# A change to a kernel

A Trainium2 kernel in Tile. Each change is traced through the code before it is run; then its result is given, and at the end why.

## The inputs

From the reference program:

~~~python
D_MODEL = 1024
BATCH = 1
SEQ = 512
DEPTH = 2
N_A = DEPTH // 2
N_B = DEPTH - N_A
EPS = 1e-6
D_FF = ((8 * D_MODEL + 3 * 256 - 1) // (3 * 256)) * 256
SSM_EXPAND = 2
D_INNER = SSM_EXPAND * D_MODEL
SSM_HEADDIM = 64
SSM_HEADS = D_INNER // SSM_HEADDIM
SSM_STATE = 128
SSM_GROUPS = 4
SSM_HPG = SSM_HEADS // SSM_GROUPS
CONV_W = 4
SSD_CHUNK = 256
D_XBC = D_INNER + 2 * SSM_GROUPS * SSM_STATE
D_SSM_IN = D_INNER + D_XBC + SSM_HEADS
NSA_HEADS = 16
NSA_KV_HEADS = 4
NSA_GROUP = NSA_HEADS // NSA_KV_HEADS
NSA_HEAD_DIM = 64
CMP_BLOCK = 32
CMP_STRIDE = 16
CMP_HIDDEN = 256
SEL_BLOCK = 64
N_SEL = 16
WINDOW = 512
Q_BLOCK = 128
N_BRANCH = 3
D_NSA_Q = NSA_HEADS * NSA_HEAD_DIM + NSA_HEADS * N_BRANCH
D_KV = 6 * NSA_KV_HEADS * NSA_HEAD_DIM
ROPE_THETA = 500000.0
ROT_DIMS = NSA_HEAD_DIM // 4
kernel_name = "yoco_mamba2_nsa_hybrid"
~~~

The reference program's inputs, by name, type and shape:

~~~text
x: float32 [1, 512, 1024]
c: float32 [1, 1024]
mod_w: float32 [2, 1024, 6144]
mod_b: float32 [2, 6144]
norm_pre_mix: float32 [2, 1024]
norm_post_mix: float32 [2, 1024]
norm_pre_ffn: float32 [2, 1024]
norm_post_ffn: float32 [2, 1024]
ffn_w_in: float32 [2, 1024, 5632]
ffn_w_out: float32 [2, 2816, 1024]
ssm_w_in: float32 [1, 1024, 5152]
ssm_conv_w: float32 [1, 4, 3072]
ssm_conv_b: float32 [1, 3072]
ssm_dt_bias: float32 [1, 32]
ssm_a_log: float32 [1, 32]
ssm_d: float32 [1, 32]
ssm_norm: float32 [1, 2048]
ssm_w_out: float32 [1, 2048, 1024]
kv_norm: float32 [1024]
kv_mod_w: float32 [1024, 2048]
kv_mod_b: float32 [2048]
w_kv: float32 [1024, 1536]
cmp_pos_k: float32 [32, 64]
cmp_w1_k: float32 [2048, 256]
cmp_w2_k: float32 [256, 64]
cmp_pos_v: float32 [32, 64]
cmp_w1_v: float32 [2048, 256]
cmp_w2_v: float32 [256, 64]
nsa_w_q: float32 [1, 1024, 1072]
nsa_w_o: float32 [1, 1024, 1024]
~~~

## The kernel

This version passes the check below. Parts that the changes do not touch are left out, as marked.

~~~python
from contextlib import ExitStack
import numpy as np
import concourse.bass as bass
import concourse.tile as tile
from concourse import mybir
from concourse._compat import with_exitstack
F32 = mybir.dt.float32
F32R = mybir.dt.float32r
BF16 = mybir.dt.bfloat16
I32 = mybir.dt.int32
AF = mybir.ActivationFunctionType
OP = mybir.AluOpType
AX = mybir.AxisListType
P = 128
S = 512
D = 1024
DFF = 2816
KD = D // P
KF = DFF // P
DI = 2048
KI = DI // P
EPS = 1e-6
NEG = -1.0e30
N_ACC = 2
MODS_SSM = (0, 0, 0, 4, 8)
MODS_FFN = (3, 4)
MODS_BEHIND = (40, 41, 42)
PLAIN = 5
FULL = [slice(0, S)]
HALVES = [slice(0, S // 2), slice(S // 2, S)]
def run(steps):
    for _ in steps:
        pass
class Weights:
    def __init__(self, kern, dram, start=0):
        self.kern, self.dram = kern, dram
        self.unit, self.skip, self.left = start // 8, start % 8, 0
        self.queue = []
    def prefetch(self):
        self.queue.append(self.kern.split_unit(self.dram[self.unit]))
        self.unit += 1
    def next(self, count=1):
        if self.left == 0:
            if not self.queue:
                self.prefetch()
            self.hi, self.lo = self.queue.pop(0)
            self.left, self.skip = 8 - self.skip, 0
        i = 8 - self.left
        self.left -= count
        assert self.left >= 0
        return (self.hi[:, i * P:(i + count) * P], self.lo[:, i * P:(i + count) * P])
    def held(self):
        assert self.left == 0
        hi, lo = self.kern.split_unit(self.dram[self.unit], held=True)
        self.unit += 1
        return [(hi[:, i * P:(i + 1) * P], lo[:, i * P:(i + 1) * P]) for i in range(8)]
class Late:
    def __init__(self, kern):
        self.kern, self.flat, self.made = kern, [], {}
    def add(self, x):
        self.flat.append(x)
    def __len__(self):
        return len(self.flat)
    def __getitem__(self, k):
        if k not in self.made:
            m = self.kern.big(dt=F32R)
            self.kern.split(m[:, 0], m[:, 1], self.flat[k])
            self.made[k] = (m[:, 0], m[:, 1])
        return self.made[k]
class Kernel:
    def __init__(self, ctx, tc, a):
        self.tc, self.nc, self.a = tc, tc.nc, a
        pool = lambda name, bufs=1, **kw: ctx.enter_context(tc.tile_pool(name=name, bufs=bufs, **kw))
        self.const = pool("const")
        self.rawp = pool("rawp", 4)
        self.wp = pool("wp", 6)
        self.t2 = pool("t2", 8)
        self.b4 = pool("b4", 33)
        self.small = pool("small", 2)
        self.psum = pool("psum", 3, space=bass.MemoryType.PSUM)
        self.dram = pool("dram", 1, space=bass.MemoryType.DRAM)
    def acc(self):
        return self.psum.tile([P, 512], F32, name="acc", bufs=N_ACC)
    def seg(self):
        return self.psum.tile([P, 512], F32, name="seg", bufs=6 - N_ACC)
    def banks(self, n, i=0):
        if n == 2:
            return [self.acc(), self.acc()] if i == 0 else [self.seg(), self.seg()]
        return [self.acc() for _ in range(min(n, N_ACC))] + [self.seg() for _ in range(n - N_ACC)]
    def mi(self):
        return self.psum.tile([P, 512], F32, name="mi", bufs=2)
    def tmp(self, shape=(P, 512), dt=F32):
        return self.t2.tile(list(shape), dt, name="t2")
    def big(self, shape=(P, 2, 512), dt=F32):
        return self.b4.tile(list(shape), dt, name="b4")
    def split(self, hi, lo, src, bias=None):
        nc = self.nc
        if bias is None:
            nc.scalar.activation(hi, src, AF.Copy)
            nc.vector.tensor_tensor(out=lo, in0=src, in1=hi.bitcast(F32), op=OP.subtract)
        else:
            nc.scalar.activation(hi, src, AF.Identity, bias=bias)
            nc.vector.scalar_tensor_tensor(out=lo, in0=src, scalar=bias, in1=hi.bitcast(F32),
                                           op0=OP.add, op1=OP.subtract)
    def split_unit(self, dram, held=False):
        nc = self.nc
        raw = self.rawp.tile([P, 1024], F32, name="raw")
        nc.sync.dma_start(raw, dram)
        if held:
            hi, lo = self.big((P, 1024), F32R), self.big((P, 1024), F32R)
        else:
            hi, lo = (self.wp.tile([P, 1024], F32R, name="w") for _ in range(2))
        self.split(hi, lo, raw)
        return hi, lo
    def mm3(self, ps, wh, wl, xh, xl, start, stop, more=False):
        nc = self.nc
        nc.tensor.matmul(ps, wh, xh, start=start, stop=False, skip_group_check=more)
        nc.tensor.matmul(ps, wh, xl, start=False, stop=False, skip_group_check=more)
        nc.tensor.matmul(ps, wl, xh, start=False, stop=stop, skip_group_check=more)
    def linear(self, weights, x, ps=None):
        ps = self.acc() if ps is None else ps
        for k, (xh, xl) in enumerate(x):
            wh, wl = weights.next()
            self.mm3(ps, wh, wl, xh, xl, k == 0, k == len(x) - 1)
        return ps
    def product(self, ps, x, w, start):
        for k in range(4):
            ks = slice(k * P, (k + 1) * P)
            self.mm3(ps, w[:, 0, ks], w[:, 1, ks], x[k][0], x[k][1], start and k == 0, k == 3, more=True)
    def factors(self, h, x, ks):
        nc = self.nc
# ... lines 132 to 135 left out
        for name, k0, sl in (("11", 0, HALVES[0]), ("21", 0, HALVES[1]), ("22", 4, HALVES[1]), ("12", 4, HALVES[0])):
            u[name] = self.tmp((P, 2, 256))
            for k, (hi, lo) in enumerate(part(k0, sl)):
                nc.vector.tensor_tensor(out=u[name][:, k], in0=hi.bitcast(F32), in1=lo.bitcast(F32), op=OP.add)
        s1, s2, s3 = (self.tmp((P, 2, 256)) for _ in range(3))
# ... lines 141 to 144 left out
        def done(name, s):
            t = self.big((P, 2, 2, 256), F32R)
            self.split(t[:, 0], t[:, 1], s)
            x.setdefault(name, []).extend((t[:, 0, k], t[:, 1, k]) for k in range(2))
# ... lines 149 to 153 left out
    def rights(self, dram, i):
        nc = self.nc
        xr, yr = (self.rawp.tile([P, 1024], F32, name="raw") for _ in range(2))
# ... lines 157 to 159 left out
        t1, t2, t3, t4 = (self.st.tile([P, 512], F32, name="st") for _ in range(4))
# ... lines 161 to 168 left out
    def seven(self, dram, units, x, done, first):
        nc = self.nc
        late = None
        for i in list(units) + [None]:
            if i is not None:
# ... lines 174 to 176 left out
                b1, b2, b3 = one[:, 0:256], two[:, 0:256], two[:, 256:512]
                self.product(b1, x["a11"], w["b11"](), True)
                nc.scalar.activation(pa[:, 0:256], b1, AF.Copy)
                self.product(b3, x["a12"], w["b21"](), True)
                nc.vector.tensor_tensor(out=pa[:, 0:256], in0=pa[:, 0:256], in1=b3, op=OP.add)
            if late is not None:
                j, lw, l1, l2, la, lb = late
                self.product(l1, x["s4"], lw["b22"](), False)
                self.product(l2, x["a22"], lw["t4"](), False)
                nc.vector.tensor_tensor(out=la[:, 256:512], in0=la[:, 256:512], in1=l2, op=OP.add)
                done(j, la, lb, l1)
                late = None
            if i is not None:
                self.product(b1, x["s2"], w["t2"](), False)
                nc.scalar.activation(pa[:, 256:512], b1, AF.Copy)
                self.product(b2, x["s3"], w["t3"](), True)
                self.product(b1, x["s1"], w["t1"](), False)
                nc.scalar.activation(pb, b1, AF.Copy)
                nc.vector.tensor_tensor(out=pb, in0=pb, in1=b2, op=OP.add)
                late = (i, w, b1, b2, pa, pb)
    def split_half(self, src):
        w = self.wp.tile([P, 2, 512], F32R, name="w")
        self.split(w[:, 0], w[:, 1], src)
        return w
    def linear_start(self, weights, x, count, parts):
        pss = self.banks(count)
        ws = [weights.held() for _ in range(count)]
        for sl in parts:
            for ps, w in zip(pss, ws):
                for k, (xh, xl) in enumerate(x):
                    self.mm3(ps[:, sl], w[k][0], w[k][1], xh[:, sl], xl[:, sl], k == 0, k == len(x) - 1)
        return pss
    def mod(self, n, behind=False):
        nc = self.nc
        raw = self.rawp.tile([P, 1024], F32, name="raw")
        nc.sync.dma_start(raw, self.a["mod"][n])
        i = nc.vector.scalar_tensor_tensor(out=raw, in0=raw, scalar=1.0, in1=self.cs, op0=OP.mult, op1=OP.mult,
                                           accum_out=self.modc[:, n:n + 1])
        if behind:
            self.tc.keep_in_program_order(i)
        nc.vector.tensor_tensor(out=self.modc[:, n:n + 1], in0=self.modc[:, n:n + 1],
                                in1=self.col("mod_b", n), op=OP.add)
    def mod_cols(self, first):
        return self.modc[:, first:first + KD]
    def col(self, name, i=0, n=1):
        o = VEC[name][0] + i
        return self.vec[:, o:o + n]
    def scale_cols(self, gain, mod0, plus):
        o = self.const.tile([P, KD], F32, name=f"sc_{gain[0]}_{gain[1]}")
        self.nc.vector.scalar_tensor_tensor(out=o, in0=self.mod_cols(mod0), scalar=float(plus),
                                            in1=self.col(gain[0], gain[1], KD), op0=OP.add, op1=OP.mult)
        return o
    def rsqrt(self, sums, n):
        nc = self.nc
        w = sums.shape[-1]
        v = self.small.tile([P, 4], F32, name="v")[:, 0:w]
        nc.vector.tensor_scalar(v, sums, -0.5 / n, -0.5 * EPS, op0=OP.mult, op1=OP.add)
        y0 = self.small.tile([P, 4], I32, name="y0")[:, 0:w]
        nc.vector.tensor_scalar(y0, v.bitcast(I32), -0.5, 519526879.0, op0=OP.mult, op1=OP.add)
        y = y0.bitcast(F32)
        t = self.small.tile([P, 4], F32, name="t")[:, 0:w]
        for i in range(3):
# ... lines 239 to 244 left out
            y2 = self.small.tile([P, 4], F32, name="y2")[:, 0:w]
# ... lines 246 to 248 left out
    def rstd(self, sums, n):
        nc = self.nc
        ps = self.mi()
        for t in range(4):
            nc.tensor.matmul(ps[:, t:t + 1], sums[:, t * P:(t + 1) * P], self.ones[:, 0:1], start=True, stop=True)
        y = self.rsqrt(ps[:, 0:4], n)
        ps = self.mi()
        for t in range(4):
            nc.tensor.transpose(ps[:, t * P:(t + 1) * P], y[:, t:t + 1].to_broadcast([P, P]), self.ident)
        return ps
    def unit_rows(self, x, out):
        nc = self.nc
        n = len(x)
        s = self.small.tile([P, 4], F32, name="sx", bufs=4)[:, 0:n]
# ... lines 263 to 274 left out
    def turned(self, xn, k, count=1):
        ps = self.mi()
        n = len(xn)
        for j in range(count):
            for t in range(n):
                at = (j * n + t) * P
                self.nc.tensor.transpose(ps[:, at:at + P], xn[t][:, (k + j) * P:(k + j + 1) * P], self.ident)
        return [ps[:, j * n * P:(j + 1) * n * P] for j in range(count)]
    def modulate(self, h, src, scale, shift, k, sl):
        nc = self.nc
        u = self.tmp((P, sl.stop - sl.start))
        if k % 2:
            nc.vector.tensor_scalar(u, src, scale[:, k:k + 1], shift[:, k:k + 1], op0=OP.mult, op1=OP.add)
        else:
            nc.scalar.activation(u, src, AF.Identity, scale=scale[:, k:k + 1], bias=shift[:, k:k + 1])
        self.split(h[k][0][:, sl], h[k][1][:, sl], u)
    def rows(self, cols):
        nc = self.nc
        o = self.big((P, D))
        for i in range(2):
            ps = self.mi()
            for j in range(4):
                nc.tensor.transpose(ps[:, j * P:(j + 1) * P], cols[:, 4 * i + j:4 * i + j + 1].to_broadcast([P, P]),
                                    self.ident)
            nc.scalar.activation(o[:, i * 512:(i + 1) * 512], ps, AF.Copy)
        return o
    def pairs(self, n):
        out = []
        for _ in range(n):
            t = self.big(dt=F32R)
            out.append((t[:, 0], t[:, 1]))
        return out
    def mm3_rows(self, ps, x, t, wh, wl, start, stop):
        nc = self.nc
        ts = slice(t * P, (t + 1) * P)
        nc.tensor.matmul(ps, x[0][:, ts], wh, start=start, stop=False)
        nc.tensor.matmul(ps, x[0][:, ts], wl, start=False, stop=False)
        nc.tensor.matmul(ps, x[1][:, ts], wh, start=False, stop=stop)
    def project_out(self, dram, x, x_src, gain, x_dst, first=None, after=None, mods=(), held=(), nk=None, at=None):
        nc = self.nc
        nk = nk or len(x)
        row = self.rows(gain)
        sq = self.small.tile([P, 2, 4], F32, name="sq")
        yg = [None] * 4
        def evacuate(ps, t, c):
            junk = self.tmp()
            nc.scalar.activation(junk, ps, AF.Square, accum_out=sq[:, c, t:t + 1])
            if yg[t] is None:
                yg[t] = self.big((P, D))
            cs = slice(512 * c, 512 * c + 512)
            nc.vector.tensor_tensor(out=yg[t][:, cs], in0=ps, in1=row[:, cs], op=OP.mult)
        cols = [0, 1]
        if first is not None:
# ... lines 328 to 330 left out
            for k in range(nk):
                wh, wl = weights.next(4)
                if at is not None and k in at:
                    at[k]()
                for t in range(4):
                    self.mm3_rows(pss[t], x[k], t, wh, wl, k == 0, k == nk - 1)
# ... lines 337 to 342 left out
        for i in range(2):
            if first is not None:
                weights = Weights(self, dram, 4 * nk)
            elif i == 0:
                held += [self.split_unit(dram[k], held=True) for k in range(len(held), nk)]
            ts = [2 * i, 2 * i + 1]
            pss = self.banks(2, i) if first is not None else self.banks(4, i)
            apart = nk if held else 6
            kept = []
            for k in range(nk):
                for ci, c in enumerate(cols):
                    if held:
                        wh, wl = (w[:, 512 * c:512 * c + 512] for w in held[k])
                    else:
                        wh, wl = weights.next(4)
                    if k >= nk - apart:
                        kept.append((k, ci, wh, wl))
                        continue
                    for t in ts:
                        self.mm3_rows(pss[2 * ci + t - ts[0]], x[k], t, wh, wl, k == 0, k == nk - 1)
            for t in ts:
                for k, ci, wh, wl in kept:
                    self.mm3_rows(pss[2 * ci + t - ts[0]], x[k], t, wh, wl, k == 0, k == nk - 1)
                for ci, c in enumerate(cols):
                    evacuate(pss[2 * ci + t - ts[0]], t, c)
            for part in ([t] for t in ts) if after is None else [ts]:
                lo, hi = part[0], part[-1] + 1
                s = self.small.tile([P, 2], F32, name="s")[:, 0:hi - lo]
                nc.vector.tensor_tensor(out=s, in0=sq[:, 0, lo:hi], in1=sq[:, 1, lo:hi], op=OP.add)
                rs = self.rsqrt(s, D)
                for t in part:
                    for cs in [slice(0, D)] if after is not None else [slice(0, 512), slice(512, D)]:
                        nc.vector.scalar_tensor_tensor(out=xin[t][:, cs], in0=yg[t][:, cs], scalar=rs[:, t - lo:t - lo + 1],
                                                       in1=xin[t][:, cs], op0=OP.mult, op1=OP.add)
# ... lines 377 to 381 left out
    def constants(self, places, name):
        t = self.big((P, sum(n for _, n in places.values())))
        self.nc.sync.dma_start(t, self.a[name])
        return lambda key: t[:, places[key][0]:places[key][0] + places[key][1]]
    def load_x(self, src):
        out = []
        for t in range(4):
            out.append(self.big((P, D)))
            self.nc.sync.dma_start(out[t], src[t])
        return out
    def x_scratch(self, name):
        return self.dram.tile([4, P, D], F32, name=name)
    def run(self, out):
        nc = self.nc
        a = self.a
        self.vec = self.const.tile([P, NVEC], F32, name="vec")
        self.modc = self.const.tile([P, 112], F32, name="modc")
        self.ident = self.const.tile([P, P], F32, name="ident")
        self.identb = self.const.tile([P, P], BF16, name="identb")
        self.ones = self.const.tile([P, P], F32, name="ones")
        crow = self.rawp.tile([P, D], F32, name="raw")[0:1]
# ... lines 403 to 407 left out
        nc.gpsimd.memset(self.ones, 1.0)
        nc.vector.tensor_copy(out=self.identb, in_=self.ident)
        for i in range(2):
            ps = self.mi()
            nc.tensor.matmul(ps, self.ones[0:1, :], crow[:, i * 512:(i + 1) * 512], start=True, stop=True)
            nc.scalar.activation(self.cs[:, i * 512:(i + 1) * 512], ps, AF.Silu)
        xa, xb, xc = (self.x_scratch(n) for n in ("xa", "xb", "xc"))
# ... lines 415 to 418 left out
    def before(self, gain, mod0, keep=None):
        h, scales = [], []
        def after(xn, sl):
            if not h:
                h.extend(self.pairs(KD))
                scales.append(self.scale_cols(gain, mod0 + 8, 1.0))
            scale = scales[0]
            for k in range(0, KD, 2):
                src = self.turned(xn, k, 2)
                for j in range(2):
                    self.modulate(h, src[j], scale, self.mod_cols(mod0), k + j, sl)
                    if keep is not None:
                        self.nc.scalar.activation(keep[k + j][:, sl], src[j], AF.Copy)
        return h, after
    def ffn(self, i, h, x_src, x_dst):
# ... lines 434 to 441 left out
        for f in range(KF):
# ... lines 443 to 447 left out
            self.split(m[:, 0], m[:, 1], s)
            mid.append((m[:, 0], m[:, 1]))
            if f >= start:
                for j in mods[(f - start) * each:(f - start + 1) * each]:
# ... lines 452 to 456 left out
        h, after = self.before(("kv_norm", 0), 96, keep)
        self.project_out(self.a["ffn_out0"], mid, x_src, gain, x_dst, first, after)
        return h, keep
    def ffn_seven(self, win, h, pss, x_src, x_dst):
# ... lines 461 to 463 left out
        def tile(f):
            if f % 2 == 0:
                flat.append(self.big())
            return flat[f // 2][:, f % 2]
        def start(f, pa, pb):
            s = self.tmp()
            nc.scalar.activation(s, pa, AF.Silu)
            m = tile(f)
            nc.vector.tensor_tensor(out=m, in0=s, in1=pb, op=OP.mult)
            mid.add(m)
        es = ExitStack()
        self.st = es.enter_context(self.tc.tile_pool(name="seven", bufs=5))
# ... lines 476 to 499 left out
        def done(i, a, b, b1):
            nc.scalar.activation(a, a, AF.Silu)
            m = tile(i // 2)
            nc.vector.tensor_tensor(out=m[:, 0:256], in0=a[:, 0:256], in1=b1, op=OP.mult)
            nc.vector.tensor_tensor(out=m[:, 256:512], in0=a[:, 256:512], in1=b, op=OP.mult)
            mid.add(m)
# ... lines 506 to 509 left out
    def conv(self, ps, j):
        nc = self.nc
        t = self.tmp()
        nc.scalar.activation(t, ps, AF.Identity, scale=self.col("conv_w", 3 * 24 + j), bias=self.col("conv_b", j))
        for i in (1, 2, 3):
            nc.vector.scalar_tensor_tensor(out=t[:, i:S], in0=ps[:, 0:S - i], scalar=self.col("conv_w", (3 - i) * 24 + j),
                                           in1=t[:, i:S], op0=OP.mult, op1=OP.add)
        return t
    def steps(self, ps, c):
# ... lines 519 to 539 left out
        dt = self.keep.tile([P, 4, 32], F32, name="dt")
        nc.vector.scalar_tensor_tensor(out=dt.rearrange("p b h -> p (b h)"), in0=p, scalar=2.0, in1=m,
                                       op0=OP.mult, op1=OP.add)
        al = self.keep.tile([P, 32], F32, name="al")
# ... lines 544 to 553 left out
        yield
        self.tc.keep_in_program_order(nc.tensor.matmul(v[:, 0:4:2], tri, da[:, 0:4:2], start=True, stop=True))
        nc.tensor.matmul(v[:, 1:4:2], tri, da[:, 1:4:2], start=True, stop=False)
        nc.tensor.matmul(v[:, 1:4:2], self.ones, da[:, 0:4:2], start=False, stop=True)
        nc.tensor.matmul(last, self.ones, da[:, 0], start=True, stop=False)
        nc.tensor.matmul(last, self.ones, da[:, 1], start=False, stop=True)
        acs = self.tmp((P, 4, 32))
        nc.vector.tensor_copy(out=acs, in_=v)
        self.nacs = self.keep.tile([P, 4, 32], F32, name="nacs")
        nc.vector.tensor_scalar(self.nacs, acs, -1.0, None, op0=OP.mult)
        self.tdt = self.keep.tile([P, 2, 32], F32, name="tdt")
# ... lines 565 to 569 left out
        for b in range(4):
            nc.tensor.transpose(pt[0:32, b * P:(b + 1) * P], acs[:, b], self.ident)
        at = self.tmp((32, 512))
        nc.scalar.activation(at, pt[0:32, :], AF.Copy)
        self.acsd = self.dram.tile([32, S], F32, name="acsd")
        nc.sync.dma_start(self.acsd, at)
        self.dt = dt
    def mamba(self, x, x_src, x_dst):
        nc = self.nc
        with ExitStack() as es:
            self.keep = es.enter_context(self.tc.tile_pool(name="ssm", bufs=1))
# ... lines 581 to 585 left out
            scale = self.const.tile([P, KD], F32, name="sc_first")
            pss = self.banks(6)
            for k in range(KD):
                self.mod(k)
# ... lines 590 to 597 left out
            def split_two(g, i):
                for u in yn[g][2 * i:2 * i + 2]:
                    m = self.big(dt=F32R)
                    self.split(m[:, 0], m[:, 1], u)
                    xo.append((m[:, 0], m[:, 1]))
            mods = range(16, 24)
            for g in range(4):
# ... lines 605 to 608 left out
                if g == 0:
                    with self.tc.manual_schedule(engines={mybir.EngineType.Activation}):
# ... lines 611 to 618 left out
                        w.prefetch()
                        ts.append(self.conv(self.linear(w, h), tiles[5]))
                        for i in range(6):
                            nc.scalar.activation(u[i], ts[i], AF.Silu)
                        z = [self.big(), self.big()]
                        w.prefetch()
                        zs.append(self.gate(w, h, z[0][:, 0]))
                        w.prefetch()
                        run(steps)
                        zs.append(self.gate(w, h, z[0][:, 1], self.seg()))
                        zs.append(self.gate(w, h, z[1][:, 0], self.seg()))
                else:
                    for i in range(6):
# ... lines 632 to 639 left out
                out, end = self.ssd(g, u[0], u[1], u[2:], w, h, c, zs, 2 if g < 3 else 0)
                yn.append(out)
                ends.append(end)
            def last():
                split_two(3, 0)
                split_two(3, 1)
            gain = self.scale_cols(("post_mix", 0), 16, 0.0)
            h, after = self.before(("pre_ffn", 0), 24)
            self.project_out(self.a["ssm_out"], xo, x_src, gain, x_dst, self.banks(4), after, range(24, 40), nk=KI,
                             at={2: ends.pop(), 6: last})
        return h
    def gate(self, w, h, out, ps=None):
        ps = self.linear(w, h, ps)
        self.nc.scalar.activation(out, ps, AF.Silu)
        return out
    def exponents(self, hd, c):
        nc = self.nc
        e = self.big((P, 768))
        nc.sync.dma_start(e[:, 0:512], self.acsd[hd:hd + 1, :].to_broadcast([P, 512]))
        v = e[:, 0:512].rearrange("p (k b l) -> p k b l", k=2, b=2)
        mask = c("mask_t")[:, None, :].to_broadcast([P, 2, P])
        nc.gpsimd.tensor_tensor(out=e[:, 512:768].rearrange("p (k l) -> p k l", k=2), in0=v[:, :, 1], in1=mask,
                                op=OP.add)
        nc.gpsimd.tensor_tensor(out=v[:, :, 0], in0=v[:, :, 0], in1=mask, op=OP.add)
        return e
    def ssd(self, g, bt, ct, xs, w, h, c, zs, ahead):
# ... lines 666 to 674 left out
        for k in range(2):
            nc.tensor.matmul(ps[:, k * 256:(k + 1) * 256], bt[:, k * 256:k * 256 + P], ct[:, k * 256:(k + 1) * 256],
                             start=True, stop=True)
        nc.scalar.activation(cb[:, 0:512], ps, AF.Copy)
        ps = self.mi()
        for k in range(2):
            nc.tensor.matmul(ps[:, k * P:(k + 1) * P], bt[:, k * 256 + P:(k + 1) * 256],
                             ct[:, k * 256 + P:(k + 1) * 256], start=True, stop=True)
        for k in range(2):
            nc.tensor.transpose(ps[:, 256 + k * P:256 + (k + 1) * P], bt[:, k * P:(k + 1) * P], self.ident)
# ... lines 685 to 689 left out
        for b in range(4):
# ... lines 691 to 693 left out
            v = ps.rearrange("p (h d) -> p h d", d=64)
            hs = slice(8 * g, 8 * g + 8)
            nc.vector.tensor_tensor(out=xd[b // 2][:, b % 2].rearrange("p (h d) -> p h d", d=64), in0=v,
                                    in1=self.dt[:, b, hs, None].to_broadcast([P, 8, 64]), op=OP.mult)
# ... lines 698 to 705 left out
        ssq = self.small.tile([P, 512], F32, name="ssq")
        out = []
        for j in range(4):
# ... lines 709 to 711 left out
            if j == 3:
                if not zs[j:]:
                    w.prefetch()
                for _ in range(ahead):
                    w.prefetch()
            for i, m in enumerate(now):
                hd = 8 * g + 2 * j + i
                for at, n, b in ((0, 256, 0), (256, 256, 2), (512, 128, 1), (640, 128, 3)):
                    nc.scalar.activation(m[:, at:at + n], m[:, at:at + n], AF.Exp, bias=self.nacs[:, b, hd:hd + 1])
                nc.vector.tensor_tensor(out=m, in0=m, in1=cb, op=OP.mult)
                mh.append(m)
            py = self.mi()
            with self.tc.manual_schedule(engines={mybir.EngineType.PE}):
                for k in range(2):
                    for i in (1, 0):
                        hc = (2 * j + i) * 64
                        nc.tensor.matmul(py[64 * i:64 * i + 64, k * 256:(k + 1) * 256], xd[k][:, 0, hc:hc + 64],
                                         mh[i][:, k * 256:(k + 1) * 256], start=True, stop=False)
                    for i in (1, 0):
                        hc = (2 * j + i) * 64
                        nc.tensor.matmul(py[64 * i:64 * i + 64, k * 256 + P:(k + 1) * 256], xd[k][:, 1, hc:hc + 64],
                                         mh[i][:, 512 + k * P:512 + (k + 1) * P], start=False, stop=True)
            pi = self.mi()
            nc.tensor.matmul(pi[:, 0:256], st[:, j * P:(j + 1) * P], ct[:, 256:512], start=True, stop=True)
            nc.vector.tensor_tensor(out=ea[:, j], in0=ea[:, j], in1=pi[:, 0:256], op=OP.mult)
            if j % 2 == 0:
# ... lines 738 to 746 left out
            if j:
                nc.vector.tensor_tensor(out=ssq, in0=ssq, in1=sq, op=OP.add)
            out.append(y)
        def end():
            rs = self.rstd(ssq, 512)
            for j in range(4):
                nc.vector.scalar_tensor_tensor(out=out[j], in0=out[j], scalar=self.col("ssm_norm", 4 * g + j), in1=rs,
                                               op0=OP.mult, op1=OP.mult)
# ... lines 755 to 771 left out
    def compress_in(self, ps, t, t2):
        nc = self.nc
        d = self.tmp((P, 2, 256))
        nc.scalar.activation(d, ps.rearrange("p (i two) -> p two i", two=2), AF.Copy)
        for i in range(2):
            for par in range(2):
                nc.sync.dma_start(t2[64 * par:64 * par + 64, 2 * t + i], d[64 * i:64 * i + 64, par])
# ... lines 779 to 792 left out
    def compress(self, blocks, which, c):
        nc = self.nc
        weights = Weights(self, self.a["cmp1_" + which])
        ps = self.mi()
        for r, (hi, lo) in enumerate(blocks):
            wh, wl = weights.next(2)
            self.mm3(ps[:, 0:256], hi, lo, wh, wl, r == 0, r == 15)
# ... lines 800 to 802 left out
        for b in range(2):
            nc.tensor.matmul(ps[:, b * P:(b + 1) * P], hid[:, b * P:(b + 1) * P], c("add_pe"), start=True, stop=True)
        ht = self.tmp((P, 2, P))
        nc.scalar.activation(ht.rearrange("p a b -> p (a b)"), ps[:, 0:256], AF.Silu)
        return ht
    def nsa(self, came, x_src, x_dst):
        nc = self.nc
        hk, xt = came
        with ExitStack() as es:
            keep = self.keep = es.enter_context(self.tc.tile_pool(name="att", bufs=1))
            c = self.constants(CST_A, "cst_a")
            self.mask_q = keep.tile([P, P], BF16, name="mask_q")
            nc.vector.tensor_copy(out=self.mask_q, in_=c("mask_q"))
            rot = self.big()
            self.cos, self.sin = rot[:, 0], rot[:, 1]
            nc.sync.dma_start(self.cos, self.a["cos"])
            nc.sync.dma_start(self.sin, self.a["sin"])
            w2 = keep.tile([P, 2, 192], F32, name="w2")
            nc.sync.dma_start(w2, self.a["cmp2"])
            kc = keep.tile([P, 4, 64], F32, name="kc")
# ... lines 823 to 831 left out
            ks = [[self.big(dt=F32R) for _ in range(2)] for _ in range(4)]
            for br in range(2):
                for t in range(2):
                    def spread(hl, br=br, t=t):
                        for i in range(2):
                            for part in range(2):
                                for half in range(2):
                                    nc.sync.dma_start(ks[2 * t + i][part][64 * half:64 * half + 64, br].bitcast(F32),
                                                      hl[64 * i:64 * i + 64, part].bitcast(F32))
                    run(self.rope(tile(), 1.0, self.tmp(), spread))
            blocks = {which: self.compress_blocks(t2[which], which) for which in "kv"}
            pv = self.banks(4)
            for k in range(KD):
                wh, wl = w.next(4)
                for b in range(4):
                    bs = slice(b * P, (b + 1) * P)
                    self.mm3(pv[b], hk[k][0][:, bs], hk[k][1][:, bs], wh, wl, k == 0, k == KD - 1)
            vt = []
            for b in range(4):
                if b % 2 == 0:
                    v2 = self.big()
                nc.scalar.activation(v2[:, b % 2], pv[b], AF.Copy)
                vt.append(v2[:, b % 2])
            scale = self.scale_cols(("pre_mix", 8), 48 + 8, 1.0)
            h = self.pairs(KD)
            for k in range(KD):
                self.modulate(h, xt[k], scale, self.mod_cols(48), k, FULL[0])
            w = Weights(self, self.a["q"])
            ps = self.linear(w, h)
            gt = self.tmp((64, 512))
            nc.scalar.activation(gt, ps[0:64], AF.Copy)
            ps = self.mi()
            for b in range(4):
                nc.tensor.transpose(ps[:, b * 64:(b + 1) * 64], gt[:, b * P:(b + 1) * P], self.ident[0:64, 0:64])
            gates = keep.tile([P, 4, 64], F32, name="gates")
            nc.vector.tensor_scalar(gates.rearrange("p a b -> p (a b)"), ps[:, 0:256], -80.0, None, op0=OP.max)
            nc.scalar.activation(gates, gates, AF.Exp, scale=-1.0)
            nc.vector.tensor_scalar(gates, gates, 1.0, None, op0=OP.add)
            nc.vector.reciprocal(gates, gates)
            flats = {}
            def queries(t):
                if t % 2 == 0:
                    flats[t // 2] = self.big()
                ps = self.acc()
                for k, (xh, xl) in enumerate(h):
                    wh, wl = w.next()
                    self.mm3(ps, wh, wl, xh, xl, k == 0, k == KD - 1)
                    yield
                yield from self.rope(ps, 0.125, flats[t // 2][:, t % 2], lambda hl: qs.update({t: hl}))
            qs = {}
            run(queries(0))
            ht = {}
            for which in "kv":
                ht[which] = self.compress(blocks[which], which, c)
            w.prefetch()
            ps = self.mi()
            for b in range(2):
                nc.tensor.matmul(ps[:, 0:P], w2[:, b, 0:P], ht["k"][:, b], start=b == 0, stop=b == 1)
            v = ps[:, 0:P].rearrange("p (h c) -> p h c", c=32)
            for i in range(2):
                nc.vector.tensor_copy(out=kc[64 * i:64 * i + 64, :, 32 * i:32 * i + 32], in_=v[64 * i:64 * i + 64])
            vc = self.big((P, 4, 2, P))
            nc.gpsimd.memset(vc, 0.0)
            rep = self.big((P, 2, 4, 4, 32))
            for b in range(2):
                nc.vector.tensor_copy(out=rep[:, b], in_=ht["v"][:, b].rearrange("p (h c) -> p h c", c=32)[:, :, None, :]
                                      .to_broadcast([P, 4, 4, 32]))
            ps = self.mi()
            for kv in range(4):
                for b in range(2):
                    nc.tensor.matmul(ps[:, 64 * kv:64 * kv + 64], rep[:, b, kv].rearrange("p a c -> p (a c)"),
                                     w2[:, b, P:192], start=b == 0, stop=b == 1)
            v = ps[:, 0:256].rearrange("p (h d) -> p h d", d=64)
            for j in range(4):
                nc.vector.tensor_copy(out=vc[32 * j:32 * j + 32, :, j // 2, 64 * (j % 2):64 * (j % 2) + 64],
                                      in_=v[32 * j:32 * j + 32])
            order = (3, 2, 1, 0)
            fills = {3: 1, 2: 1, 1: 2, 0: 5}
            units = [(t, b) for t in range(8) for b in order]
            o, pos, pcs, p, held = [], {}, {}, {}, []
            def av(t, b):
                if b == order[0]:
                    pos[t] = self.acc()
                self.weigh(pos[t], p.pop((t, b)), vt, t, b, b == order[0])
                if b == order[-1]:
                    nc.tensor.matmul(pos[t], vc[:, t // 2, t % 2], pcs[t // 2], start=False, stop=True,
                                     skip_group_check=True)
                    m = self.big(dt=F32R)
                    self.split(m[:, 0], m[:, 1], pos.pop(t))
                    o.append((m[:, 0], m[:, 1]))
            with self.tc.manual_schedule(engines={mybir.EngineType.PE, mybir.EngineType.Activation}):
                w.prefetch()
                p[0, order[0]] = self.scores(qs[0], ks[0], 0, order[0])
                fill, behind, small = queries(1), iter(()), iter(())
                for _ in range(KD + 1):
                    next(fill)
                self.normalise(p[0, order[0]], gates, 0, order[0])
                for n, (t, b) in enumerate(units):
                    if b == order[0]:
                        behind, fill = fill, queries(t + 2) if t + 2 < 8 else iter(())
                        if t % 2 == 0:
                            pcs[t // 2] = self.tmp()
                            small = self.compressed(flats[t // 2], kc[:, t // 2], gates, t // 2, c, pcs[t // 2])
                    nxt = units[n + 1] if n + 1 < len(units) else None
                    if nxt is not None:
                        p[nxt] = self.scores(qs[nxt[0]], ks[nxt[0] // 2], nxt[0], nxt[1])
                    if b == order[0]:
                        next(behind, None)
                    done = self.turn_over(p[t, b], b, 0)
                    if n:
                        av(*units[n - 1])
                    done += self.turn_over(p[t, b], b, 1)
                    p[t, b]["w"] = done
                    for _ in range(fills[b]):
                        next(fill, None)
                    if nxt is not None:
                        self.normalise(p[nxt], gates, *nxt)
                    if t + 3 < 8 and b == order[1]:
                        w.prefetch()
                    if (t, b) in ((6, 2), (7, 3), (7, 1)):
                        held.append(self.split_unit(self.a["o"][len(held)]))
                    next(behind, None)
                    next(small, None)
                    if b == order[0]:
                        next(small, None)
                av(*units[-1])
            gain = self.scale_cols(("post_mix", 8), 48 + 16, 0.0)
            h, after = self.before(("pre_ffn", 8), 48 + 24)
            self.project_out(self.a["o"], o, x_src, gain, x_dst, after=after, held=held)
        return h
    def compressed(self, flat, kc, gates, kv, c, o):
        nc = self.nc
        add = c("cmp_add").rearrange("p (b c) -> p b c", c=32)
        ok = c("cmp_ok").rearrange("p (b c) -> p b c", c=32)
        ps = self.mi()
        for b in range(4):
            for i in range(2):
                nc.tensor.matmul(ps[:, b * P + 64 * i:b * P + 64 * i + 64], flat[:, i, b * P:(b + 1) * P], kc,
                                 start=True, stop=True)
        s = self.tmp((P, 4, 4, 32))
        sv = s.rearrange("p b h c -> p (b h) c")
        pv = ps.rearrange("p (b h c) -> p b h c", b=4, h=4)
        nc.vector.tensor_tensor(out=s, in0=pv, in1=add[:, :, None, :].to_broadcast([P, 4, 4, 32]), op=OP.add)
        yield
        m = self.small.tile([P, 16], F32, name="cm")
        nc.vector.tensor_reduce(m, sv, axis=AX.X, op=OP.max)
        nc.vector.tensor_tensor(out=sv, in0=sv, in1=m[:, :, None].to_broadcast([P, 16, 32]), op=OP.subtract)
        yield
        nc.scalar.activation(s, s, AF.Exp)
        nc.vector.tensor_tensor(out=s, in0=s, in1=ok[:, :, None, :].to_broadcast([P, 4, 4, 32]), op=OP.mult)
        yield
        d = self.small.tile([P, 4, 4], F32, name="cd")
        dv = d.rearrange("p b h -> p (b h)")
        nc.vector.tensor_reduce(dv, sv, axis=AX.X, op=OP.add)
        nc.vector.tensor_scalar(dv, dv, 1.0, None, op0=OP.max)
        nc.vector.reciprocal(dv, dv)
        nc.vector.tensor_tensor(out=d, in0=d, in1=gates[:, :, 12 * kv:12 * kv + 12:3], op=OP.mult)
        nc.vector.tensor_tensor(out=sv, in0=sv, in1=dv[:, :, None].to_broadcast([P, 16, 32]), op=OP.mult)
        yield
        ps = self.mi()
        for b in range(4):
            nc.tensor.transpose(ps[:, b * P:(b + 1) * P], s[:, b].rearrange("p h c -> p (h c)"), self.ident)
        nc.scalar.activation(o, ps, AF.Copy)
    def scores(self, q, ks, t, b):
        nc = self.nc
        n = (b + 1) * P
        bs = slice(b * P, n)
        both = b < 2
        nm = self.small.tile([P, 4], F32, name="nm", bufs=4)
        d = self.small.tile([P, 4], F32, name="d", bufs=4)
        if both:
            pt = self.big((P, 4, n))
            p = [pt[:, i] for i in range(4)]
        else:
            pt = [self.big((P, 2, n)) for _ in range(2)]
            p = [pt[i // 2][:, i % 2] for i in range(4)]
        for br in range(1 if both else 2):
            banks = [self.seg(), self.seg()]
            for n_pass, (x, y) in enumerate(((0, 0), (0, 1), (1, 0))):
                for i in range(2):
                    at = slice(64 * i, 64 * i + 64)
                    if both:
                        v, k = banks[i][:, 0:2 * n].rearrange("p (r k) -> p r k", r=2), ks[y][at, :, 0:n]
                    else:
                        v, k = banks[i][:, 0:n], ks[y][at, br, 0:n]
                    nc.tensor.matmul(v, q[at, x, bs], k, start=n_pass == 0, stop=False, skip_group_check=True)
            for i in range(2):
                for r in range(2 if both else 1):
                    nc.tensor.matmul(banks[i][:, (r + 1) * n - P:(r + 1) * n], self.identb, self.mask_q, start=False,
                                     stop=True, skip_group_check=True)
            for i in range(2):
                per = 2 if both else 1
                o = 2 * i + br
                nc.vector.tensor_reduce(nm[:, o:o + per], banks[i][:, 0:per * n].rearrange("p (r k) -> p r k", k=n),
                                        axis=AX.X, op=OP.max, negate=True)
                for r in range(per):
                    nc.scalar.activation(p[o + r], banks[i][:, r * n:(r + 1) * n], AF.Exp, bias=nm[:, o + r:o + r + 1],
                                         accum_out=d[:, o + r:o + r + 1])
        return {"p": p, "d": d}
    def normalise(self, unit, gates, t, b):
        nc = self.nc
        d = unit["d"]
        nc.vector.reciprocal(d, d)
        g = gates[:, b, 6 * t:6 * t + 6].rearrange("p (i r) -> p i r", r=3)[:, :, 1:3]
        nc.vector.tensor_tensor(out=d.rearrange("p (i r) -> p i r", r=2), in0=d.rearrange("p (i r) -> p i r", r=2),
                                in1=g, op=OP.mult)
        for i, p in enumerate(unit["p"]):
            nc.vector.tensor_scalar(p, p, d[:, i:i + 1], None, op0=OP.mult)
    def turn_over(self, unit, b, part):
        nc = self.nc
        n = (b + 1) * P
        per = {0: 4, 1: 2}.get(b, 1)
        if b == 0:
            js = [] if part else [0]
        else:
            js = range(2 // per * part, 2 // per * (part + 1))
        out = []
        if b and part == 0 or b == 0 and part == 0:
            unit["wt"] = [self.big((P, 4, n))] if b < 2 else [self.big((P, 2, n)) for _ in range(2)]
        wt = unit["wt"]
        w = [wt[0][:, i] for i in range(4)] if b < 2 else [wt[i // 2][:, i % 2] for i in range(4)]
        for j in js:
            ps = self.mi()
            for i in range(per):
                for a in range(b + 1):
                    nc.tensor.transpose(ps[:, i * n + a * P:i * n + (a + 1) * P],
                                        unit["p"][j * per + i][:, a * P:(a + 1) * P], self.ident)
            o = wt[0][:, j * per:(j + 1) * per].rearrange("p i k -> p (i k)") if b < 2 else w[j]
            if part or b == 0:
                nc.scalar.activation(o, ps[:, 0:per * n], AF.Copy)
            else:
                nc.vector.tensor_copy(out=o, in_=ps[:, 0:per * n])
            out += w[j * per:(j + 1) * per]
        return out
    def weigh(self, po, unit, vt, t, b, first):
        bs = slice(b * P, (b + 1) * P)
        kv = t // 2
        for r in range(2):
            for a in range(b + 1):
                for i in range(2):
                    self.nc.tensor.matmul(po[64 * i:64 * i + 64, bs],
                                          vt[a][:, r * 256 + kv * 64:r * 256 + kv * 64 + 64],
                                          unit["w"][2 * i + r][:, a * P:(a + 1) * P],
                                          start=first and r == 0 and a == 0, stop=True,
                                          skip_group_check=True)
@with_exitstack
def trunk(ctx, tc, a, out):
    Kernel(ctx, tc, a).run(out)
ROT_SWAP = list(range(8, 16)) + list(range(0, 8)) + list(range(16, 32))
def _places(items):
    at, o = {}, 0
    for name, n in items:
        at[name] = (o, n)
        o += n
    return at, o
VEC, NVEC = _places([("mod_b", 112), ("pre_mix", 16), ("post_mix", 16), ("pre_ffn", 16), ("post_ffn", 16),
                     ("kv_norm", 8), ("conv_w", 96), ("conv_b", 24), ("ssm_norm", 16), ("ssm_d", 16),
                     ("dt_bias", 1), ("pe_k", 16), ("pe_v", 16)])
CST_M, _ = _places([("tri", 128), ("mask_t", 128)])
CST_A, _ = _places([("mask_q", 128), ("add_pe", 128), ("cmp_add", 128), ("cmp_ok", 128)])
def _constants():
    i = np.arange(P)
    t = i[:, None, None] + P * np.arange(4)[None, :, None]
    cc = np.arange(32)[None, None, :]
    ok = ((16 * cc + 31 <= t) & (cc < 31)).reshape(P, 128)
    m = [i[:, None] <= i[None, :], np.where(i[:, None] <= i[None, :], 0.0, NEG)]
    q = [np.where(i[None, :] <= i[:, None], 0.0, NEG), np.eye(P) + (i[:, None] == 31), np.where(ok, 0.0, NEG), ok]
    m, q = (np.concatenate([np.asarray(v, np.float32) for v in x], 1) for x in (m, q))
    half = 8
    inv = np.float32(500000.0) ** (-np.arange(half, dtype=np.float32) / np.float32(half))
    ang = np.arange(S, dtype=np.float32)[None, :] * inv.astype(np.float32)[:, None]
    cos, sin = np.ones((64, S), np.float32), np.zeros((64, S), np.float32)
    cos[0:8] = cos[8:16] = np.cos(ang)
    sin[8:16] = np.sin(ang)
    sin[0:8] = -np.sin(ang)
    return np.eye(P, dtype=np.float32), m, q, np.concatenate([cos, cos]), np.concatenate([sin, sin])
def _cols(v):
    return np.ascontiguousarray(v).reshape(-1, P).T
def _blocks(w, order):
    k, n = w.shape
    b = w.reshape(k // P, P, n // P, P).transpose(0, 2, 1, 3)
    i = np.array(order)
    b = b[i[:, 0], i[:, 1]]
    return np.ascontiguousarray(b.reshape(-1, 8, P, P).transpose(0, 2, 1, 3)).reshape(-1, P, 8 * P)
def _plain(w, tiles=None):
    k, n = w.shape[0] // P, w.shape[1] // P
    return _blocks(w, [(i, j) for j in (range(n) if tiles is None else tiles) for i in range(k)])
def _halves(w):
    return _blocks(w, [(k, n) for c in range(2) for k in range(w.shape[0] // P) for n in range(4 * c, 4 * c + 4)])
def _rows(w, width):
    k, n = w.shape
    per = 1024 // n
    return np.ascontiguousarray(w.reshape(k // P // per, per, P, n).transpose(0, 2, 1, 3)).reshape(-1, P, 1024)
def prepare(i):
    g = {k: np.asarray(v) for k, v in i.items()}
    r = {"c": g["c"], "a_log": g["ssm_a_log"].reshape(1, 32)}
    r["x"] = g["x"][0].reshape(4, P, D)
    r["mod"] = np.concatenate([g["mod_w"][0].T, g["mod_w"][1].T, g["kv_mod_w"].T]).reshape(112, P, D)
    vec = [_cols(g["mod_b"].reshape(-1)), _cols(g["kv_mod_b"])]
    for n in ("norm_pre_mix", "norm_post_mix", "norm_pre_ffn", "norm_post_ffn", "kv_norm"):
        vec.append(_cols(g[n].reshape(-1)))
    vec += [_cols(g["ssm_conv_w"][0].reshape(-1)), _cols(g["ssm_conv_b"][0]), _cols(g["ssm_norm"][0])]
    vec += [_cols(np.repeat(g["ssm_d"][0], 64)), np.tile(g["ssm_dt_bias"][0], 4)[:, None]]
    for n in "kv":
        vec.append(g["cmp_pos_" + n].reshape(16, P).T)
    r["vec"] = np.ascontiguousarray(np.concatenate(vec, 1))
    r["ident"], r["cst_m"], r["cst_a"], r["cos"], r["sin"] = _constants()
    w = g["ssm_w_in"][0]
    z, xbc, dt = w[:, :DI], w[:, DI:DI + 3072], w[:, DI + 3072:]
    w = np.concatenate([np.tile(dt, (1, 4)), z, xbc], 1)
    tiles = [0]
    for q in range(4):
        tiles += [17 + 16 + q, 17 + 20 + q] + [17 + 4 * q + j for j in range(4)] + [1 + 4 * q + j for j in range(4)]
    r["ssm_in"] = _blocks(w, [(k, n) for k in range(KD) for n in tiles[:6]]
                          + [(k, n) for n in tiles[6:] for k in range(KD)])
    r["ssm_out"] = _halves(g["ssm_w_out"][0])
    for j in range(2):
        n = PLAIN if j else KF
        order = [(k, t) for f in range(n) for t in (f, KF + f) for k in range(KD)]
        order += [(k, t) for f in range(n, KF) for h in range(2) for t in (f, KF + f) for k in range(4 * h, 4 * h + 4)]
        r[f"ffn_in{j}"] = _blocks(g["ffn_w_in"][j], order)
        r[f"ffn_out{j}"] = _halves(g["ffn_w_out"][j])
    w = g["w_kv"]
    k = _plain(w, [0, 1, 2, 3, 4, 5, 8, 9])
    v = _rows(np.concatenate([w[:, 768:1024], w[:, 1280:1536]], 1), 512)
    r["kv"] = np.concatenate([k, v])
    w = g["nsa_w_q"][0]
    gate = w[:, D:]
    r["q"] = _plain(np.concatenate([gate, gate, gate[:, :32], w[:, :D]], 1))
    r["o"] = _blocks(g["nsa_w_o"][0], [(k, n) for k in range(KD) for n in range(KD)])
    for n in "kv":
        r["cmp1_" + n] = _rows(g["cmp_w1_" + n], 256)
    w2 = np.concatenate([g["cmp_w2_k"], g["cmp_w2_k"], g["cmp_w2_v"]], 1)
    r["cmp2"] = np.ascontiguousarray(w2.reshape(2, P, 192).transpose(1, 0, 2))
    return {k: np.ascontiguousarray(v) for k, v in r.items()}
def kernel(**inputs):
    import concourse.bacc as bacc
    from concourse.bass_utils import run_bass_kernel_spmd
    arrays = {f"in_{k}_dram": v for k, v in prepare(inputs).items()}
    nc = bacc.Bacc("TRN2", target_bir_lowering=False, num_devices=1)
    a = {k[3:-5]: nc.dram_tensor(k, v.shape, F32, kind="ExternalInput").ap() for k, v in arrays.items()}
    out = nc.dram_tensor("out_0_dram", (4, P, D), F32, kind="ExternalOutput").ap()
    with tile.TileContext(nc) as tc:
        trunk(tc, a, out)
    r = run_bass_kernel_spmd(nc, [arrays], core_ids=[0])
    return np.asarray(r.results[0]["out_0_dram"]).reshape(1, S, D)
~~~

## The check

Each version is built for the chip and then run in the instruction-level simulator with its race detector on. The run must end, and the outputs must be finite and agree with the reference within bounds. A version can fail by a data race, a semaphore race, a deadlock, NaN or inf, wrong values, a read of memory that it has not written, or a refusal by the build. The simulator fills memory that was never written with NaN and refuses most reads of bytes that still belong to an earlier tile. Tile gives a tile its slot at its first write; tiles of one tag take their slots in the order in which the code first writes them, while other ready work may be reordered; a deadlock over slots is found when the kernel is built.

## Change 1, to the kernel above

~~~diff
--- before.py
+++ after.py
@@ -1015,10 +1015,12 @@
                     else:
                         v, k = banks[i][:, 0:n], ks[y][at, br, 0:n]
                     nc.tensor.matmul(v, q[at, x, bs], k, start=n_pass == 0, stop=False, skip_group_check=True)
-            for i in range(2):
-                for r in range(2 if both else 1):
-                    nc.tensor.matmul(banks[i][:, (r + 1) * n - P:(r + 1) * n], self.identb, self.mask_q, start=False,
-                                     stop=True, skip_group_check=True)
+            for r in range(2 if both else 1):
+                for s in range(2):
+                    for i in range(2):
+                        at = slice(64 * (i ^ s), 64 * (i ^ s) + 64)
+                        nc.tensor.matmul(banks[i][:, (r + 1) * n - P:(r + 1) * n], self.identb[at], self.mask_q[at],
+                                         start=False, stop=s == 1, skip_group_check=True)
             for i in range(2):
                 per = 2 if both else 1
                 o = 2 * i + br
~~~

### Trace

1. The diff has one hunk, in `scores`. The mask matmul `matmul(banks[i][...], self.identb, self.mask_q, start=False, stop=True)` with K=128 becomes two K=64 matmuls on `self.identb[at]` and `self.mask_q[at]`, with `at = slice(64 * (i ^ s), 64 * (i ^ s) + 64)`. The loop order becomes r, s, i, and `stop=s == 1`. It touches the two `seg` PSUM tiles `banks[0]` and `banks[1]`, columns `(r + 1) * n - P:(r + 1) * n`, and the bf16 tiles `identb` and `mask_q`. No pool, tag or allocation changes.

2. Is the sum the same? `identb[at]` is [64, 128] and `mask_q[at]` is [64, 128]. The product is out[m, c] = sum over k in `at` of ident[k, m] * mask[k, c]. That gives mask[m, c] for m in `at` and 0 for the other 64 output partitions. For fixed i, s = 0 and s = 1 give `i ^ s` both values, so each bank receives rows 0:64 and rows 64:128 once. The zeros multiply bf16 of -1e30, which is finite, so no NaN arises. The arithmetic agrees with the old single matmul.

3. Columns by hand. b = 3: n = 512, r = 0, columns 384:512. b = 2: 256:384. b = 1 (`both`): n = 256, columns 128:256 and 384:512. b = 0: n = 128, columns 0:128 and 128:256. All lie within 512 fp32 and within what the score passes wrote, `0:2 * n` or `0:n`.

4. Written-bits. `start=n_pass == 0` clears the bank, and the same matmul writes all 128 partitions over these columns, setting the bits. Every new matmul has `start=False` and adds. The Trainium skill, "PSUM — Partial Sum Buffer", states that the last flag has no observable effect, so `stop=s == 1` changes no value.

5. Operands. Both are bf16 in SBUF and both start at partition 0 or both at 64, a legal row position. The output starts at partition 0 with M = 128. `identb` is written in `run` by `tensor_copy(out=self.identb, in_=self.ident)`, and `mask_q` in `nsa` by `tensor_copy(out=self.mask_q, in_=c("mask_q"))`, both whole, before any call of `scores`. The names `s` and `at` shadow nothing that is read later in `scores`.

6. Row tiles per bank. The score passes use `at = slice(64 * i, 64 * i + 64)`, so bank 0 is written only from row tile 0 and bank 1 only from row tile 64. The old mask matmul used the full array. The new PE sequence for the first call, t = 0, b = 3, br = 0, after the last pass (bank 0 row 0, then bank 1 row 64), is:
 - s=0, i=0: bank 0, row tile 0
 - s=0, i=1: bank 1, row tile 64
 - s=1, i=0: bank 0, row tile 64
 - s=1, i=1: bank 1, row tile 0

 Bank 0 is now written from row tile 0 and then from row tile 64. Bank 1 is written from row tile 64 and then from row tile 0. Each write covers all four quadrants and columns 384:512.

7. Does anything order (s=0, i=0) against (s=1, i=0)? Both are TensorE instructions on one PSUM tile, and Tile gives two TensorE instructions queue order only, with no semaphore. The `manual_schedule` on PE fixes that order but adds no wait. The Trainium skill, "PSUM — Partial Sum Buffer", quotes the rule that different row tiles cannot access one bank at the same time and that software must synchronise them. It reports the collision error at four or more fp32 columns per matmul, and here N = 128.

8. Does the interleave separate them? One matmul lies between the two writes to bank 0, and it runs on row tile 64. The third matmul must follow it on that tile. In bank 1, the second (row 64) and fourth (row 0) matmuls have the third between them, on row 64. The Trainium skill, "TensorE: Matmul & The Clock Gate", states that matmuls start and end in program order, while different row groups run concurrently, starting about 4 ns apart. That orders the end of the first before the end of the third, not before its start. With 128 columns streaming in about 56 ns and a drain near 175 ns, the spacing is a matter of timing and no wait guarantees it.

9. Middle and last trips. For b = 1, r = 0 ends with bank 0 on row 64 and bank 1 on row 0. Then r = 1, s = 0, i = 0 writes bank 0 from row 0, two instructions after the row-64 write, at different columns of the same bank. The pattern repeats in every unit up to (7, 0).

10. Readers. `tensor_reduce` and the `Exp` activation read `banks[i]` after its last writer, and Tile places those cross-engine waits. Slot counts for `seg` are unchanged, so no deadlock enters.

11. Forecast. Values, bits, bounds and operands close in steps 2 to 5. The remaining fault is two TensorE writes from different row tiles into one bank with only queue order between them, first met at `scores(qs[0], ks[0], 0, 3)`. The expected failure is a PSUM bank conflict. A pass would need the intervening matmul to count as ordering, and a refusal at build is the lesser alternative.

Verdict before the run: it fails with a data race (chance of passing: 30 in 100).

### Result

The version failed with a data race.

~~~text
PsumBankConflict: PSUM bank conflict (core 0): PE WRITE(seg_7652) and the earlier PE WRITE(seg_7652) both use PSUM bank 4, partitions 0-31, and nothing orders them: the earlier instruction is PE instruction #4085 and engine PE is only synchronized with PE instructions through #4078. PSUM collision: two Tensor Engine matmuls from different row tiles (stationary operands at SBUF partitions 0 and 64, tiling mode 64x128) write the same PSUM bank quadrant (partitions 0-127 and 0-127) without ordering. The PE array runs different row tiles of one tiling mode concurrently; on trn2 this is NRT error 1004 (PSUM_COLLISION) at 4 or more fp32 columns per matmul and silently wrong sums at 1-2 columns.
Prior Instruction I-7660 :  PE Matmult out=[dt.float32@seg_7652_set+384:[[512, 128], [1, 128]]] in=[dt.bfloat16@mask_q_6651_set:[[128, 64], [1, 128]], dt.bfloat16@identb_81_set:[[128, 64], [1, 128]]] start_tensor_calc=False stop_tensor_calc=False tile_size=(64, 128) tile_position=(0, 0) ldweights=False 
Current Instruction I-7662 :  PE Matmult out=[dt.float32@seg_7652_set+384:[[512, 128], [1, 128]]] in=[dt.bfloat16@mask_q_6651_set+8192:[[128, 64], [1, 128]], dt.bfloat16@identb_81_set+8192:[[128, 64], [1, 128]]] start_tensor_calc=False stop_tensor_calc=True tile_size=(64, 128) tile_position=(64, 0) ldweights=False  update:S[PE_49]++1
~~~

## Trying a fix

Step 7 found this fault: the message's row tiles 0 and 64, both writing seg_7652 from column 384 in bank 4, are bank 0's s = 0 and s = 1 mask matmuls. Each bank needs one row tile, so the opposite halves must also exist at its own partitions.

~~~diff
--- before.py
+++ after.py
@@ -814,4 +814,8 @@
             self.mask_q = keep.tile([P, P], BF16, name="mask_q")
             nc.vector.tensor_copy(out=self.mask_q, in_=c("mask_q"))
+            self.swapped = keep.tile([P, 2, P], BF16, name="swapped")
+            for j, src in enumerate((self.identb, self.mask_q)):
+                for i in range(2):
+                    nc.sync.dma_start(self.swapped[64 * i:64 * i + 64, j], src[64 - 64 * i:128 - 64 * i])
             rot = self.big()
             self.cos, self.sin = rot[:, 0], rot[:, 1]
@@ -1019,6 +1023,7 @@
                 for s in range(2):
                     for i in range(2):
-                        at = slice(64 * (i ^ s), 64 * (i ^ s) + 64)
-                        nc.tensor.matmul(banks[i][:, (r + 1) * n - P:(r + 1) * n], self.identb[at], self.mask_q[at],
+                        at = slice(64 * i, 64 * i + 64)
+                        e, m = (self.swapped[:, 0], self.swapped[:, 1]) if s else (self.identb, self.mask_q)
+                        nc.tensor.matmul(banks[i][:, (r + 1) * n - P:(r + 1) * n], e[at], m[at],
                                          start=False, stop=s == 1, skip_group_check=True)
             for i in range(2):
~~~

Bank i now receives score passes and both mask halves from row tile 64 * i, where queue order is enough. Each half of the identity meets the same half of the mask, so the sum is unchanged. The swapped tile adds 512 bytes per partition in the att pool; the printed allocations appear to leave room, but left-out lines could change that. Four bf16 copies between partitions are new, with waits placed by Tile. Chance of passing: 88 in 100.

The patched version passed the check.

The run confirms that the half copies, their four copies between partitions and the space in the `att` pool are accepted, though the patched version was not run on a chip. The patch cures the fault and keeps both K=64 halves; it gives up 512 bytes per partition. "Each bank needs one row tile" is too strong: a wait between the row tiles, or the earlier K=128 mask matmul, also meets the rule.

## Why change 1 failed

The rule stands in the message and in the page cited in step 7: different row tiles of one tiling mode may not access one bank quadrant at the same time, and software must order them. Before the change, `slice(64 * i, 64 * i + 64)` tied the K=64 score passes of each bank to one row tile, and the mask matmul used the full array.

That page reports error 1004 on trn2 for such a collision at four or more columns, so a chip is exposed at 128 columns; this was not run on a chip.

The trace in hindsight. Steps 6 and 7 decided it, with the columns counted in step 3. The result settles the doubts of steps 8 and 11: the matmul lying between the two writes does not count as ordering, and the build does not refuse the K=64 operands. Step 5 rested partly on `run`, whose load of `self.ident` is not printed. The bank 1 pair and the step 9 pair were not reached in the failing run; the patched version has neither, since its `at` depends on `i` alone.

To carry over. When a change splits a matmul along K so that operands start at different partitions, list for each PSUM bank the row tiles that write it. Two row tiles of one tiling mode into one bank quadrant need a wait or an explicit drain between them, and alternating banks between them supplies neither.
